# A change to a kernel

A Trainium2 kernel in raw Bass. Each change is traced through the code before it is run; then its result is given, and at the end why.

## The inputs

From the reference program:

~~~python
D_MODEL = 1024
BATCH = 1
SEQ = 512
DEPTH = 2
CHUNK = 64
EPS = 1e-6
N_EVEN = (DEPTH + 1) // 2
N_ODD = DEPTH // 2
A_WIDTH = 512
A_BLOCKS = 8
A_BLOCK = A_WIDTH // A_BLOCKS
CONV_WIDTH = 4
RG_C = 8.0
B_HEADS = 8
B_HEAD_DIM = 64
B_WIDTH = B_HEADS * B_HEAD_DIM
LEFT_CHUNKS = 8
BAND = LEFT_CHUNKS + 1
REL_CLIP = 256
AB_IN = 2 * A_WIDTH + 3 * B_WIDTH
AB_MIX = A_WIDTH + B_WIDTH
C_HEADS = 8
C_DK = 128
C_DV = 128
C_WIDTH = C_HEADS * C_DK
C_IN = 2 * C_HEADS * C_DK + 2 * C_HEADS * C_DV
N_GROUPS = 4
EXPERTS_PER_GROUP = 8
N_EXPERTS = N_GROUPS * EXPERTS_PER_GROUP
TOP_K = 2
D_EXPERT = 512
MOE_BLOCK = 128
kernel_name = "hybrid_rglru_chunkattn_hgrn2_hmoe"
_drawn_inputs = setup_inputs
def setup_inputs(seed: int = 0) -> dict:
    key = jax.random.key(seed)
    ks = jax.random.split(key, 24)
    def nrm(k, shape, scale):
        return jax.random.normal(k, shape, jnp.float32) * scale
    u = jax.random.uniform(ks[11], (N_EVEN, A_WIDTH), jnp.float32, minval=0.9, maxval=0.999)
    log_a = jnp.log(u) / RG_C
    rg_lambda = log_a - jnp.log(-jnp.expm1(log_a))
    return {
        "x": nrm(ks[0], (BATCH, SEQ, D_MODEL), 1.0),
        "norm_mix_g": 1.0 + nrm(ks[1], (DEPTH, D_MODEL), 0.02),
        "norm_ffn_g": 1.0 + nrm(ks[2], (DEPTH, D_MODEL), 0.02),
        "norm_final_g": 1.0 + nrm(ks[3], (D_MODEL,), 0.02),
        "ab_w_in": nrm(ks[4], (N_EVEN, D_MODEL, AB_IN), D_MODEL ** -0.5),
        "ab_conv_w": nrm(ks[5], (N_EVEN, CONV_WIDTH, A_WIDTH), CONV_WIDTH ** -0.5),
        "ab_conv_b": nrm(ks[6], (N_EVEN, A_WIDTH), 0.01),
        "rg_w_a": nrm(ks[7], (N_EVEN, A_BLOCKS, A_BLOCK, A_BLOCK), A_BLOCK ** -0.5),
        "rg_b_a": nrm(ks[8], (N_EVEN, A_WIDTH), 0.01),
        "rg_w_x": nrm(ks[9], (N_EVEN, A_BLOCKS, A_BLOCK, A_BLOCK), A_BLOCK ** -0.5),
        "rg_b_x": nrm(ks[10], (N_EVEN, A_WIDTH), 0.01),
        "rg_lambda": rg_lambda,
        "attn_rel_bias": nrm(ks[12], (N_EVEN, B_HEADS, 2 * REL_CLIP + 1), 0.1),
        "ab_w_out": nrm(ks[13], (N_EVEN, AB_MIX, D_MODEL), AB_MIX ** -0.5),
        "c_w_in": nrm(ks[14], (N_ODD, D_MODEL, C_IN), D_MODEL ** -0.5),
        "c_lb_logits": nrm(ks[15], (N_ODD + 1, C_WIDTH), 0.5),
        "c_norm_g": 1.0 + nrm(ks[16], (N_ODD, C_HEADS * C_DV), 0.02),
        "c_w_out": nrm(ks[17], (N_ODD, C_HEADS * C_DV, D_MODEL), (C_HEADS * C_DV) ** -0.5),
        "moe_router_group": nrm(ks[18], (DEPTH, D_MODEL, N_GROUPS), D_MODEL ** -0.5),
        "moe_router_expert": nrm(ks[19], (DEPTH, D_MODEL, N_EXPERTS), D_MODEL ** -0.5),
        "moe_w_gate": nrm(ks[20], (DEPTH, N_EXPERTS, D_MODEL, D_EXPERT), D_MODEL ** -0.5),
        "moe_w_up": nrm(ks[21], (DEPTH, N_EXPERTS, D_MODEL, D_EXPERT), D_MODEL ** -0.5),
        "moe_w_down": nrm(ks[22], (DEPTH, N_EXPERTS, D_EXPERT, D_MODEL), D_EXPERT ** -0.5),
    }
def setup_inputs(seed=0):
    import zlib
    import numpy as np
    out = dict(_drawn_inputs(seed))
    spreads = {}
    factors = {'norm_final_g': 8.991, 'rg_b_a': 22.563, 'rg_b_x': 5.039, 'c_norm_g': 3.296}
    for name, (base, spread) in spreads.items():
        noise = np.random.default_rng([zlib.crc32(name.encode()), seed]).standard_normal(out[name].shape)
        drawn = base * np.exp(spread * noise) if base else spread * noise
        out[name] = __import__('jax').numpy.asarray(drawn.astype(out[name].dtype))
    for name, factor in factors.items():
        out[name] = (out[name] * factor).astype(out[name].dtype)
    return out
~~~

## The kernel

This version passes the check below. Parts that the changes do not touch are left out, as marked.

~~~python
from contextlib import ExitStack
import numpy as np
import concourse.bass as bass
from concourse import mybir
ALU = mybir.AluOpType
ACT = mybir.ActivationFunctionType
AX = mybir.AxisListType
F32 = mybir.dt.float32
U32 = mybir.dt.uint32
I32 = mybir.dt.int32
P = 128
D = 1024
T = 512
NT = T // P
NC = D // P
# ... lines 16 to 21 left out
LEVELS = 7
NG, NPG = 4, 8
NE = NG * NPG
F = 512
FC = F // P
CAP = 64
BLOCKS = T // CAP
# ... lines 29 to 41 left out
        self.eng, self.sem, self.base, self.n = eng, sem, 0, 0
# ... lines 43 to 46 left out
def trunk(nc, x, cols, final_g, ab_w_in, rg_w_a, rg_w_x, bias_rev, ab_w_out, c_w_in, c_w_out, router,
          w_gate, w_up, w_down, out, phases=4):
    with ExitStack() as ctx:
        def sb(name, shape, dt=F32):
            return ctx.enter_context(nc.sbuf_tensor("sb_" + name, shape, dt))
        def sem(name):
            return ctx.enter_context(nc.semaphore(name))
# ... lines 54 to 56 left out
        ident = sb("ident", [P, P])
# ... lines 58 to 86 left out
        scr = sb("scr", [P, 13000])
# ... lines 88 to 91 left out
        ps = [ctx.enter_context(nc.psum_tensor(f"ps{b}", [P, 512], F32)) for b in range(8)]
# ... lines 93 to 98 left out
        def carve(base, sizes):
            views, pos = {}, 0
            for name, shape in sizes:
                n = int(np.prod(shape))
                v = base[:, pos:pos + n]
                if len(shape) == 2:
                    v = v.rearrange("p (a b) -> p a b", a=shape[0])
                elif len(shape) == 3:
                    v = v.rearrange("p (a b c) -> p a b c", a=shape[0], b=shape[1])
                views[name] = v
                pos += n
            assert pos <= base.shape[1], (pos, base.shape)
            return views
        m0 = carve(scr[:], [("y", (8, T)), ("q", (4, T)), ("k", (4, T)), ("strip", (2, T)), ("mx", (32,)),
                            ("nmx", (32,)), ("sum", (32,)), ("rs", (32,)), ("s", (3, T)), ("pt", (2, T)),
                            ("wa", (4, P)), ("wx", (4, P))])
        m0.update(carve(flat(ring_b), [("ga", (4, T)), ("xc", (4, T)), ("r", (4, T)), ("i", (4, T)), ("a", (4, T)),
                                       ("v", (4, T))]))
        m0.update(carve(flat(xh), [("xa", (4, T + 4))]))
        m0.update(carve(scr[:], [("rtab", (640,))]))
        m1 = carve(scr[:], [("q", (2, T)), ("kk", (2, T)), ("b", (2, T)), ("v", (2, T)), ("sg", (2, T)),
                            ("f", (T,)), ("e", (2, T)), ("qk", (2, T)), ("attn", (2, T)), ("eb", (T,)),
# ... lines 121 to 128 stand in the diff
        filled = [sem(f"filled{b}") for b in range(8)]
        drained = [sem(f"drained{b}") for b in range(8)]
        ring_in = {(r, s): sem(f"ring_in_{r}{s}") for r in "ab" for s in range(3)}
        x_in, vec_in, diag_in, router_in, final_in = (sem(n) for n in ("x_in", "vec_in", "diag_in", "router_in",
                                                                       "final_in"))
        rtab_in, rtab_full, rtab_out, strip_ready = (sem(n) for n in ("rtab_in", "rtab_full", "rtab_out",
                                                                      "strip_ready"))
        strip_in = [sem(f"strip_in{j}") for j in range(2)]
        made, dve_made, diag_zero, eps_made = (sem(n) for n in ("made", "dve_made", "diag_zero", "eps_made"))
        dve_step, pool_step = sem("dve_step"), sem("pool_step")
        lam_exp, cl_ready, lb_in, lb_exp, lb_ready = (sem(n) for n in ("lam_exp", "cl_ready", "lb_in", "lb_exp",
                                                                       "lb_ready"))
        lam_in = sem("lam_in")
        ss_ready, std_ready, rstd_ready, xh_ready, h_ready = (sem(n) for n in ("ss_ready", "std_ready", "rstd_ready",
                                                                               "xh_ready", "h_ready"))
        out_ready, out_stored = sem("out_ready"), sem("out_stored")
        xc_ready, rg_x, rg_a, rg_t, rg_m2, rg_m, gelu_in, gelu_t, ya_ready = (
            sem(n) for n in ("xc_ready", "rg_x", "rg_a", "rg_t", "rg_m2", "rg_m", "gelu_in", "gelu_t", "ya_ready"))
        score_max, prob_exp, prob_ready = sem("score_max"), sem("prob_exp"), sem("prob_ready")
        (f_ready, kk_ready, lf_ready, b_ready, sgg_ready, e_sub, e_exp, qk_ready, eb_ready, dl_sub, dl_exp, qe_ready,
         kh_ready, osq_ready, rs_ready, y_ready) = (
            sem(n) for n in ("f_ready", "kk_ready", "lf_ready", "b_ready", "sgg_ready", "e_sub", "e_exp", "qk_ready",
                             "eb_ready", "dl_sub", "dl_exp", "qe_ready", "kh_ready", "osq_ready", "rs_ready",
                             "y_ready"))
        (xh_stored, route_in, route_exp, one_hot, slots_hot, table_ready, flag_ready, ring_done) = (
            sem(n) for n in ("xh_stored", "route_in", "route_exp", "one_hot", "slots_hot", "table_ready",
                             "flag_ready", "ring_done"))
        pool_rows = sem("pool_rows")
# ... lines 157 to 163 stand in the diff
        yrow_in = [sem(f"yrow_in{j}") for j in range(2)]
        ov = [{k: sem(f"more{l}_{k}") for k in ("w", "pe", "dve", "act", "idx", "gather", "scatter", "tab", "tabpe",
# ... lines 166 to 171 stand in the diff
                for half in range(2):
                    bk.add(("xt", n, t, half), 2 * t + half)
        def plan_out(l):
            for nb in range(2):
                for t in range(NT):
                    bk.add(("out", l, t, nb), nb * 4 + t)
        def plan_moe(l):
            bk.add(("lg", l), 6)
# ... lines 180 to 186 stand in the diff
            for m in range(4):
                bk.add((name, m), first + m)
        for m in range(4):
            bk.add(("ra", m), 4 + m % 2)
            bk.add(("ix", m), 6 + m % 2)
        for name, first in (("k", 0), ("v", 4)):
            for m in range(4):
                bk.add((name, m), first + m)
# ... lines 195 to 223 left out
        def wait_full(eng, job):
            b, n = bk.jobs[job]
            eng.wait_ge(filled[b], n + 1)
        def wait_drained(eng, job):
            b, n = bk.jobs[job]
            eng.wait_ge(drained[b], n + 1)
        def drains(ins, job):
# ... lines 231 to 237 stand in the diff
        def place(lst, r, s):
            loads[(r, s)] += 1
            lst.append((r, s, loads[(r, s)]))
# ... lines 241 to 251 left out
        def wblock(r, s, n):
            return rings[r][:, s, :].rearrange("p (c n) -> p c n", c=n)
# ... lines 254 to 257 left out
        def _(sp):
            for t in range(NT):
                sp.dma_start(h[:, t, :], x[0, t * P:(t + 1) * P, :]).then_inc(x_in, 16)
            sp.dma_start(vec[:], cols).then_inc(vec_in, 16)
            def w0_load(i):
                r, s, _ = w0_in[i]
                src = ab_w_in[0][:, i * 512:(i + 1) * 512] if i < 5 else \
                    ab_w_out[0][:, (i - 5) * 512:(i - 4) * 512]
                sp.dma_start(wblock(r, s, NC), src.rearrange("(c p) n -> p c n", p=P)).then_inc(ring_in[(r, s)], 16)
            w0_load(0)
            w0_load(1)
            sp.wait_ge(diag_zero, 2)
            for dst, src in ((m0["wa"], rg_w_a), (m0["wx"], rg_w_x)):
                for par in range(2):
                    sp.dma_start(dst[64 * par:64 * par + 64, :, 64 * par:64 * par + 64],
                                 src[0, par::2].rearrange("n c d -> c n d")).then_inc(diag_in, 16)
            w0_load(2)
            sp.dma_start(m0["rtab"][0:HEADS_B, 255:639], bias_rev[:, 0:384]).then_inc(rtab_in, 16)
            sp.wait_ge(rtab_full, 2)
            sp.dma_start(bias_d, m0["rtab"][0:HEADS_B, :]).then_inc(rtab_out, 16)
            sp.wait_ge(rtab_out, 16)
            def strip(hd):
                if hd >= 2:
                    wait_drained(sp, ("S", 4 * (hd - 2) + 3))
# ... lines 282 to 286 left out
            sp.dma_start(rt[:].rearrange("p a b c -> p (a b c)"), router).then_inc(router_in, 16)
            last_of = [("xa", 3), ("ga", 3), ("q", 3), ("k", 3), ("v", 3)]
            for i in range(3, 7):
                wait_full(sp, last_of[i - 3])
                w0_load(i)
            for hd in range(2, HEADS_B):
                strip(hd)
# ... lines 294 to 300 stand in the diff
            def moe_loads(l):
                if l == 0:
                    sp.wait_ge(ya_ready, 1)
                    wait_full(sp, ("O", NA - 1))
                expert_load(l, 0, 0, True)
                for nb in range(2):
                    wait_full(sp, ("out", l, NT - 1, nb))
                expert_load(l, 1, 1, True)
                with sp.Fori(0, NE // 2 - 1) as i:
                    expert_load(l, i * 2 + 2, 0, False)
                    expert_load(l, i * 2 + 3, 1, False)
            def more_loads(l):
                sp.wait_ge(flag_ready, l + 1)
                more = sp.value_load(flag[0:1, l:l + 1], min_val=0, max_val=1)
                o = ov[l]
                with sp.If(more > 0):
# ... lines 317 to 323 stand in the diff
            more_loads(0)
            sp.wait_ge(ring_done, 1)
            for i, (r, s, _) in enumerate(w1_in):
                if 3 <= i < HEADS_C:
                    wait_full(sp, ("c", i - 3, 3))
                if i >= HEADS_C:
                    wait_full(sp, ("c", i - 3, 3))
                if i < HEADS_C:
                    sp.dma_start(rings[r][:, s, :], c_w_in[i]).then_inc(ring_in[(r, s)], 16)
                else:
                    nb = i - HEADS_C
                    sp.dma_start(wblock(r, s, NC), c_w_out[0][:, nb * 512:(nb + 1) * 512]
# ... lines 336 to 338 left out
            for t in range(NT):
                sp.wait_ge(out_ready, t + 1)
                sp.dma_start(out[0, t * P:(t + 1) * P, :], xh[:, t, :]).then_inc(out_stored, 16)
            sp.wait_ge(out_stored, 16 * NT)
        @block.tensor
        def _(pe):
            def opens(job):
                b, n = bk.jobs[job]
                if n > 0:
                    pe.wait_ge(drained[b], n)
                return ps[b]
            def fills(ins, job):
                ins.then_inc(filled[bk.jobs[job][0]], 1)
# ... lines 352 to 443 left out
                wait_drained(pe, ("O", n))
            out_proj(0, w0_in[5:7], m0["y"])
            def rows_in(l, e, k, j):
# ... lines 447 to 498 stand in the diff
                        for i in range(2 * NT):
                            mm = nc.tensor.matmul(ps[6][0:CAP, 0:NE], me["A"][:, i // NT, i % NT, :],
                                                  me["B"][:, i // NT, i % NT, :], start=(i == 0), stop=(i == 2 * NT - 1))
                        mm.then_inc(o["tabpe"], 1)
                    with pe.Fori(0, NE) as e:
                        with pe.Fori(0, per_e) as b:
                            n = e * per_e + b
# ... lines 506 to 525 stand in the diff
                pe.wait_ge(router_in, 16)
                dst = opens(("lg", l))
                for t in range(NT):
                    xT_ready(n, [t])
                    for c in range(NC):
                        mm = nc.tensor.matmul(dst[:, t * 64:t * 64 + NG + NE], xT[:, c, t * P:(t + 1) * P],
                                              rt[:, l, c, :], start=(c == 0), stop=(c == NC - 1))
                fills(mm, ("lg", l))
                pe.wait_ge(one_hot, l + 1)
# ... lines 535 to 543 left out
                pe.wait_ge(slots_hot, l + 1)
                dst = opens(("tab", l))
                for i in range(2 * NT):
                    mm = nc.tensor.matmul(dst[0:CAP, 0:NE], me["A"][:, i // NT, i % NT, :],
# ... lines 548 to 559 stand in the diff
            def proj1(H, k):
                r, s, n = w1_in[H]
                if k == 0:
                    pe.wait_ge(ring_in[(r, s)], 16 * n)
                w = rings[r][:, s, :].rearrange("p (c k n) -> p c k n", c=NC, k=4)
                dst = opens(("c", H, k))
                if k == 2:
                    for t in range(NT):
                        for c in range(NC):
                            mm = nc.tensor.matmul(dst[:, t * P:(t + 1) * P], xT[:, c, t * P:(t + 1) * P], w[:, c, k, :],
                                                  start=(c == 0), stop=(c == NC - 1))
# ... lines 571 to 639 left out
        def _(act):
            A = nc.scalar.activation
            def norm(n):
                for t in range(NT):
# ... lines 644 to 659 left out
                    A(xh[:, t, :], h[:, t, :], ACT.Copy, scale=rstd[:, n, t:t + 1]).then_inc(xh_ready, 1)
                    if n % 2 == 1:
                        l = n // 2
                        act.wait_ge(xh_ready, n * NT + t + 1)
                        act.dma_start(xg_d[l][t * P:(t + 1) * P, :], xh[:, t, :]).then_inc(xh_stored, 16)
            norm(0)
            act.wait_ge(lam_in, 1)
            A(lamt[:, 1, :], lamt[:, 0, :], ACT.Exp, scale=-1.0).then_inc(lam_exp, 1)
            act.wait_ge(lb_in, 2)
            A(lbt[:, 2:4, :], lbt[:, 0:2, :], ACT.Exp).then_inc(lb_exp, 1)
            for m in range(4):
                wait_full(act, ("xa", m))
                drains(A(m0["xa"][:, m, 3:3 + T], bank(("xa", m))[:], ACT.Copy), ("xa", m))
            for m in range(4):
                wait_full(act, ("ga", m))
                drains(A(m0["ga"][:, m, :], bank(("ga", m))[:], ACT.Copy), ("ga", m))
            for m in range(4):
                for name, dst, b in (("ra", "r", "b_a"), ("ix", "i", "b_x")):
                    wait_full(act, (name, m))
                    drains(A(m0[dst][:, m, :], bank((name, m))[:], ACT.Sigmoid, bias=at[b][:, m:m + 1]), (name, m))
            act.wait_ge(cl_ready, 2)
            for m in range(4):
                wait_drained(act, ("ra", m))
                A(m0["a"][:, m, :], m0["r"][:, m, :], ACT.Exp, scale=cl[:, 0, m:m + 1]).then_inc(rg_a, 1)
            act.wait_ge(rg_a, 4)
            for m in range(4):
                A(m0["r"][:, m, :], m0["r"][:, m, :], ACT.Tanh, scale=cl[:, 1, m:m + 1]).then_inc(rg_t, 1)
            act.wait_ge(gelu_in, 1)
            A(m0["xa"][:, :, 0:T], m0["xa"][:, :, 0:T], ACT.Tanh, scale=GELU_B).then_inc(gelu_t, 1)
            for m in range(4):
                wait_full(act, ("k", m))
                drains(A(m0["k"][:, m, :], bank(("k", m))[:], ACT.Copy), ("k", m))
            act.wait_ge(rg_m2, 1)
            A(m0["xc"], m0["xc"], ACT.Sqrt).then_inc(rg_m, 1)
            for m in range(4):
                wait_full(act, ("v", m))
                drains(A(m0["v"][:, m, :], bank(("v", m))[:], ACT.Copy), ("v", m))
            for n in range(NA + 1):
                if n < NA:
                    N = (n % NT + 1) * P
                    act.wait_ge(score_max, n + 1)
                    A(m0["s"][:, n % 3, 0:N], m0["s"][:, n % 3, 0:N], ACT.Exp, bias=m0["nmx"][:, n:n + 1],
                      accum_out=m0["sum"][:, n:n + 1]).then_inc(prob_exp, 1)
                if n >= 1:
                    q = n - 1
                    N = (q % NT + 1) * P
                    wait_full(act, ("T", q))
# ... lines 707 to 752 stand in the diff
                act.wait_ge(ov_done, l + 1)
                for t in range(NT):
                    if t >= 2:
                        act.wait_ge(h_ready, l * 2 * NT + 2 * (t - 1))
                    for k in range(2):
                        act.dma_start(me["rows"][:, 2 * (t % 2) + k, :],
# ... lines 759 to 761 left out
            def exp_level(G, L):
                act.wait_ge(e_sub, G * LEVELS + L)
                A(m1["e"][:, L % 2, :], m1["e"][:, L % 2, :], ACT.Exp).then_inc(e_exp, 1)
            for H in range(HEADS_C + 2):
                new, G, O = H < HEADS_C, H - 1, H - 2
                core, outp = 0 <= G < HEADS_C, O >= 0
                if core:
# ... lines 769 to 774 left out
                    A(m1["eb"], m1["b"][:, G % 2, :], ACT.Exp).then_inc(eb_ready, 1)
                    act.wait_ge(dl_sub, G + 1)
                    A(m1["dl"], m1["dl"], ACT.Exp).then_inc(dl_exp, 1)
                if new:
# ... lines 779 to 782 left out
                    drains(A(m1["f"], bank(("c", H, 0))[:], ACT.Sigmoid), ("c", H, 0))
                if outp:
# ... lines 785 to 787 left out
                    A(m1["sq"], bank(("o", O))[:], ACT.Square).then_inc(osq_ready, 1)
# ... lines 789 to 791 left out
                if new:
# ... lines 793 to 795 left out
                    A(m1["b"][:, H % 2, :], m1["f"], ACT.Ln).then_inc(lf_ready, 1)
                if outp:
# ... lines 798 to 800 left out
                    drains(A(m1["rs"], bank(("osum", O))[:], ACT.Ln, bias=eps_t[:, 0:1], scale=1.0 / P), ("osum", O))
# ... lines 802 to 828 left out
        def _(pool):
# ... lines 830 to 865 left out
            def gather_rows(l, j):
                pool.sem_inc(moving, 1)
# ... lines 868 to 870 left out
            def scatter_rows(l, j):
                pool.sem_inc(moving, 1)
                g.indirect_dma_start(out=y_d[l], out_offset=bass.IndirectOffsetOnAxis(ap=si[j][:, 0:1], axis=0),
                                     in_=me["rows"][0:CAP, 2 + j, :], in_offset=None,
                                     bounds_check=2 * T - 1, oob_is_err=False).then_inc(scattered[j], 16)
            def moe(l):
                base = moe_base[l]
# ... lines 878 to 880 left out
                g.memset(me["rows"][0:CAP, 0:2, :], 0.0).then_inc(pool_rows, 1)
                pool.wait_ge(pool_rows, l + 1)
                pool.wait_ge(table_ready, l * 2 + 2)
                pool.wait_ge(xh_stored, 16 * NT * (l + 1))
# ... lines 885 to 888 left out
                def step(e, k, j, ahead=True):
                    c = e * 2 + (IC + 2)
                    if ahead:
                        pool.wait_ge(filled[BX], e + (base[BX] + 1))
# ... lines 893 to 896 left out
                    if not (isinstance(k, int) and k == 0):
                        pool.wait_ge(scattered[j], k * 16 + 16 * (l * (NE // 2)))
                    elif l > 0:
# ... lines 900 to 907 stand in the diff
                with pool.Fori(1, NE // 2 - 1) as i:
                    step(i * 2, i, 0)
# ... lines 910 to 912 left out
                for j in range(2):
                    pool.wait_ge(scattered[j], 16 * (l + 1) * (NE // 2))
                more_blocks(l)
                pool.sem_inc(ov_done, 1)
            def more_blocks(l):
                pool.wait_ge(flag_ready, l + 1)
                more = pool.value_load(flag[0:1, l:l + 1], min_val=0, max_val=1)
                o, per_e = ov[l], BLOCKS - 1
                with pool.If(more > 0):
                    pool.wait_ge(o["pe"], 1)
                    pool.wait_ge(o["tab"], 2 * per_e)
                    with pool.Fori(0, NE) as e:
                        with pool.Fori(0, per_e) as b:
# ... lines 926 to 930 left out
                            pool.sem_inc(moving, 1)
# ... lines 932 to 935 left out
                            pool.sem_inc(moving, 1)
# ... lines 937 to 941 left out
                            pool.sem_inc(moving, 1)
# ... lines 943 to 991 left out
        def _(dve):
# ... lines 993 to 1121 left out
            def route(l):
                lg, em, key, M0, M1, M = (me[k] for k in ("lg", "em", "key", "M0", "M1", "M"))
# ... lines 1124 to 1160 left out
                v.tensor_tensor(M, M0, M1, ALU.add).then_inc(one_hot, 1)
                st.then(v.tensor_tensor(ex[:, :, 0:NG], lg[:, :, 0:NG], one(wt(0), NG), ALU.subtract))
                v.tensor_tensor(ex[:, :, NG], wt(3), wt(2), ALU.subtract).then_inc(route_in, 1)
# ... lines 1164 to 1169 left out
                for k, Mk in ((0, M0), (1, M1)):
                    st.then(v.tensor_tensor(me["B"][:, k, :, :], Mk, one(tokval[:, k, :], NE), ALU.mult))
                    ins = v.tensor_tensor(me["A"][:, k, :, :], row(iota, CAP), one(pos[:, k, :], CAP), ALU.is_equal)
                    if k == 0:
                        st.then(ins)
                    else:
                        ins.then_inc(slots_hot, 1)
                drains(v.tensor_reduce(w[:, 5, 0:1], bank(job)[:, 256:256 + NE], AX.X, ALU.max), job)
                wait_drained(dve, job)
                v.tensor_scalar(flag[:, l:l + 1], w[:, 5, 0:1], CAP + 0.5, None, ALU.is_gt).then_inc(flag_ready, 1)
# ... lines 1180 to 1188 left out
                v.tensor_copy(ri[:], tab[:, 1, :]).then_inc(table_ready, 1)
                v.tensor_tensor(xi[:], tab[:, 1, :], tab[:, 2, :], ALU.add).then_inc(table_ready, 1)
                dve.wait_ge(route_exp, l + 1)
# ... lines 1192 to 1195 left out
                st.then(v.tensor_tensor(gates[:, 1, :], gates[:, 0, :], ex[:, :, NG], ALU.mult))
            def times_gain(l, dst):
                g8 = at["ffn_g"][:, l * NC:(l + 1) * NC].unsqueeze(2).broadcast_to([P, NC, CAP])
                return v.tensor_tensor(dst.rearrange("p (c t) -> p c t", c=NC),
                                       ps[BX][:].rearrange("p (c t) -> p c t", c=NC), g8, ALU.mult)
            def turned(l, e, j):
# ... lines 1202 to 1229 stand in the diff
                o, per_e = ov[l], BLOCKS - 1
                s2 = o["step"]
                with dve.If(more > 0):
                    dve.wait_ge(o["pe"], 1)
                    tab = me["tab"][0:CAP, :, :]
                    with dve.Fori(0, per_e) as b:
                        so = Steps(dve, s2)
                        so.base = b * 5
                        so.then(v.tensor_scalar(iota[:], iota[:], float(CAP), None, ALU.add))
                        for k in range(2):
                            ins = v.tensor_tensor(me["A"][:, k, :, :], iota[:].unsqueeze(1).broadcast_to([P, NT, CAP]),
                                                  me["pos"][:, k, :].unsqueeze(2).broadcast_to([P, NT, CAP]),
                                                  ALU.is_equal)
# ... lines 1243 to 1250 left out
                        v.tensor_tensor(xio[:, bass.ds(b * NE, NE)], tab[:, 1, :], tab[:, 2, :], ALU.add
                                        ).then_inc(o["tab"], 1)
                        dve.wait_ge(o["tab"], b * 2 + 2)
# ... lines 1254 to 1269 stand in the diff
                    dve.wait_ge(yrow_in[j], 32 * (2 * l + t // 2 + 1))
                    for k in range(2):
                        v.scalar_tensor_tensor(out=h[:, t, :], in0=me["rows"][:, 2 * j + k, :],
                                               scalar=gates[:, k, t:t + 1], in1=h[:, t, :], op0=ALU.mult,
                                               op1=ALU.add).then_inc(h_ready, 1)
                        dve.wait_ge(h_ready, l * 2 * NT + 2 * t + k + 1)
            def moe(l):
# ... lines 1277 to 1290 stand in the diff
            st.then(v.tensor_tensor(lbt[:, 0, :], lbt[:, 2, :], lbt[:, 3, :], ALU.add))
            st.then(v.reciprocal(lbt[:, 0, :], lbt[:, 0, :]))
            st.then(v.tensor_tensor(lb[:], lbt[:, 2, :], lbt[:, 0, :], ALU.mult))
# ... lines 1294 to 1296 left out
            def sub_level(G, L):
# ... lines 1298 to 1304 left out
                last = G * LEVELS + L - 2 if L > 2 else G * LEVELS + (0 if L == 1 else -1)
                if last > 0:
                    dve.wait_ge(qk_ready, last)
                v.tensor_tensor(e[:, :, 0:m], mid, b[:, :, 0:m], ALU.subtract)
                v.tensor_tensor(e[:, :, m:2 * m], b[:, :, m:2 * m], mid, ALU.subtract).then_inc(e_sub, 1)
            def take_level(G, L):
                job = ("lev", G, L)
                src = bank(job)[:].rearrange("p (a b) -> p a b", a=NT)
                dst = m1["attn"][:, G % 2, :].rearrange("p (a b) -> p a b", a=NT)
                wait_full(dve, job)
                if L == 0:
                    if G >= 2:
                        wait_full(dve, ("o", G - 2))
                    drains(v.tensor_tensor(dst, src, ident[:].unsqueeze(1).broadcast_to([P, NT, P]), ALU.mult), job)
                else:
                    wait_drained(dve, ("lev", G, L - 1))
                    drains(v.copy_predicated(dst, masks[:, L - 1, :].bitcast(U32).unsqueeze(1).broadcast_to([P, NT, P]), src), job)
            for H in range(HEADS_C + 2):
# ... lines 1323 to 1353 left out
                if core:
# ... lines 1355 to 1363 left out
                    stt, src = m1["st"][:, G % 2, :], bank(job)
# ... lines 1365 to 1417 left out
~~~

## The check

Each version is built for the chip and then run in the instruction-level simulator with its race detector on. The run must end, and the outputs must be finite and agree with the reference within bounds. A version can fail by a data race, a semaphore race, a deadlock, NaN or inf, wrong values, a read of memory that it has not written, or a refusal by the build. The simulator fills memory that was never written with NaN and refuses most reads of bytes that still belong to an earlier tile.

## Change 1, to the kernel above

~~~diff
--- before.py
+++ after.py
@@ -121,8 +121,8 @@
                             ("qe", (2, T)), ("dl", (3, P)), ("kh", (3, P)), ("st", (2, 3 * P)), ("sq", (T,)),
                             ("rs", (T,))])
         m1.update(carve(flat(xh), [("y", (8, T))]))
-        me = carve(scr[:], [("rows", (4, D)), ("xgT", (2, NC * CAP)), ("hT", (2, FC * CAP)), ("silu", (2, FC * CAP)),
-                            ("yT", (2, NC * CAP)), ("lg", (NT, NG + NE)), ("em", (NT, NE)), ("key", (NT, NE)),
+        me = carve(scr[:], [("rows", (4, D)), ("xgT", (2, NC * CAP)), ("hT", (FC * CAP,)), ("silu", (2, F)),
+                            ("hrow", (F,)), ("lg", (NT, NG + NE)), ("em", (NT, NE)), ("key", (NT, NE)),
                             ("M0", (NT, NE)), ("M1", (NT, NE)), ("M", (NT, NE)), ("pos", (2, NT)),
                             ("A", (2, NT, CAP)), ("B", (2, NT, NE)), ("g4", (NT, NG)), ("goh", (NT, NG)),
                             ("ex", (NT, 5)), ("tab", (3, NE)), ("w", (12, NT)), ("fin_g", (D,))])
@@ -157,7 +157,7 @@
         ov_done = sem("more_done")
         moving = sem("moving")
         turning = sem("turning")
-        hidden = sem("hidden")
+        silu_ready, half_out = sem("silu_ready"), sem("half_out")
         idx_copied = sem("idx_copied")
         gathered = [sem(f"gathered{j}") for j in range(2)]
         scattered = [sem(f"scattered{j}") for j in range(2)]
@@ -166,6 +166,7 @@
                                                 "step")} for l in range(2)]
         bk = Banks(8)
         moe_base = []
+        BX, BG, BH, BY = 0, 1, 2, 3
         NA = HEADS_B * NT
         def plan_norm(n):
             for t in range(NT):
@@ -180,7 +181,7 @@
             bk.add(("pos", l), 7)
             bk.add(("tab", l), 6)
             moe_base.append(list(bk.uses))
-            for b in range(6):
+            for b in (BX, BG, BH, BY):
                 bk.uses[b] += NE
         plan_norm(0)
         for name, first in (("xa", 0), ("ga", 4), ("q", 0)):
@@ -231,7 +232,6 @@
             ins.then_inc(drained[bk.jobs[job][0]], 1)
         def bank(job):
             return ps[bk.jobs[job][0]]
-        BX, BG, BU, BY, BZ = 0, 1, 2, 3, 4
         rings = {"a": ring_a, "b": ring_b}
         loads = {key: 0 for key in ring_in}
         w0_in, w1_in, e_loads = [], [], []
@@ -294,7 +294,7 @@
             def expert_load(l, e, j, first):
                 r = exp_ring(j)
                 srcs = [w[l, bass.ds(e, 1)].rearrange("a (c p) n -> p (a c) n", p=P) for w in (w_gate, w_up, w_down)]
-                for s, b in enumerate((BG, BU, BY)):
+                for s, b in enumerate((BG, BG, BY)):
                     if not first:
                         sp.wait_ge(filled[b], e + (moe_base[l][b] - 1))
                     sp.dma_start(wblock(r, s, (NC, NC, FC)[s]), srcs[s]).then_inc(ring_in[(r, s)], 16)
@@ -317,7 +317,7 @@
                     with sp.Fori(0, NE) as e:
                         srcs = [w[l, bass.ds(e, 1)].rearrange("a (c p) n -> p (a c) n", p=P)
                                 for w in (w_gate, w_up, w_down)]
-                        sp.wait_ge(o["pe"], e * (5 * (BLOCKS - 1)) + 1)
+                        sp.wait_ge(o["pe"], e * (4 * (BLOCKS - 1)) + 1)
                         for s in range(3):
                             sp.dma_start(wblock("a", s, (NC, NC, FC)[s]), srcs[s]).then_inc(o["w"], 16)
             moe_loads(0)
@@ -447,52 +447,53 @@
                 pe.wait_ge(gathered[j], k * 16 + 16 * (l * (NE // 2) + 1))
                 pe.wait_ge(drained[BX], e + moe_base[l][BX])
                 pe.sem_inc(turning, 1)
+                turn_in(j).then_inc(filled[BX], 1)
+            def turn_in(j):
                 for c in range(NC):
                     mm = nc.tensor.transpose(ps[BX][:, c * CAP:(c + 1) * CAP],
                                              me["rows"][0:CAP, j, c * P:(c + 1) * P], ident[0:CAP, 0:CAP])
-                mm.then_inc(filled[BX], 1)
-            def widen(b, w, src):
-                out_c, in_c = w.shape[2] // P, w.shape[1]
-                for m in range(out_c):
-                    for c in range(in_c):
-                        mm = nc.tensor.matmul(ps[b][:, m * CAP:(m + 1) * CAP], w[:, c, m * P:(m + 1) * P],
-                                              src[:, c * CAP:(c + 1) * CAP], start=(c == 0), stop=(c == in_c - 1))
                 return mm
-            def rows_back(src):
-                for z in range(2):
-                    for c in range(4):
-                        mm = nc.tensor.transpose(ps[BZ + z][0:CAP, c * P:(c + 1) * P],
-                                                 src[:, (z * 4 + c) * CAP:(z * 4 + c + 1) * CAP], ident[:])
-                    yield z, mm
-            def rows_out(l, e, j):
-                pe.wait_ge(drained[BY], e + (moe_base[l][BY] + 1))
-                for z in range(2):
-                    pe.wait_ge(drained[BZ + z], e + moe_base[l][BZ + z])
-                pe.sem_inc(turning, 1)
-                for z, mm in rows_back(me["yT"][:, j, :]):
-                    mm.then_inc(filled[BZ + z], 1)
-            def expert(l, e, k, j, first=False, last=False):
+            def gate_up(r, j):
+                for c in range(NC):
+                    for s in range(2):
+                        mm = nc.tensor.matmul(ps[BG][64 * s:64 * s + CAP, :], me["xgT"][:, j, c * CAP:(c + 1) * CAP],
+                                              wblock(r, s, NC)[:, c, :], start=(c == 0), stop=(c == NC - 1))
+                return mm
+            def turn_hidden():
+                for c in range(FC):
+                    mm = nc.tensor.transpose(ps[BH][:, c * CAP:(c + 1) * CAP], me["hrow"][0:CAP, c * P:(c + 1) * P],
+                                             ident[0:CAP, 0:CAP])
+                return mm
+            def down(r):
+                for c in range(FC):
+                    for z in range(2):
+                        mm = nc.tensor.matmul(ps[BY][64 * z:64 * z + CAP, :], me["hT"][:, c * CAP:(c + 1) * CAP],
+                                              wblock(r, 2, FC)[:, c, z * 512:(z + 1) * 512],
+                                              start=(c == 0), stop=(c == FC - 1))
+                return mm
+            def expert(l, e, k, j, last=False):
                 base, r = moe_base[l], exp_ring(j)
                 pe.wait_ge(drained[BX], e + (base[BX] + 1))
-                for s, b in ((0, BG), (1, BU)):
+                for s in range(2):
                     pe.wait_ge(ring_in[(r, s)], k * 16 + 16 * (e_loads[l][(r, s)] + 1))
-                    pe.wait_ge(drained[b], e + base[b])
-                    widen(b, wblock(r, s, NC), me["xgT"][:, j, :]).then_inc(filled[b], 1)
+                pe.wait_ge(drained[BG], e + base[BG])
+                gate_up(r, j).then_inc(filled[BG], 1)
                 if not last:
                     rows_in(l, e + 1, k + j, 1 - j)
-                if not first:
-                    rows_out(l, e - 1, 1 - j)
+                pe.wait_ge(drained[BG], e + (base[BG] + 1))
+                pe.wait_ge(drained[BH], e + base[BH])
+                pe.sem_inc(turning, 1)
+                turn_hidden().then_inc(filled[BH], 1)
                 pe.wait_ge(ring_in[(r, 2)], k * 16 + 16 * (e_loads[l][(r, 2)] + 1))
-                pe.wait_ge(hidden, e + (l * NE + 1))
+                pe.wait_ge(drained[BH], e + (base[BH] + 1))
                 pe.wait_ge(drained[BY], e + base[BY])
-                widen(BY, wblock(r, 2, FC), me["hT"][:, j, :]).then_inc(filled[BY], 1)
+                down(r).then_inc(filled[BY], 1)
             def more_blocks(l):
                 pe.wait_ge(flag_ready, l + 1)
                 more = pe.value_load(flag[0:1, l:l + 1], min_val=0, max_val=1)
                 o, per_e = ov[l], BLOCKS - 1
                 with pe.If(more > 0):
-                    for z in range(2):
-                        pe.wait_ge(drained[BZ + z], moe_base[l][BZ + z] + NE)
+                    pe.wait_ge(drained[BY], moe_base[l][BY] + NE)
                     pe.sem_inc(o["pe"], 1)
                     with pe.Fori(0, per_e) as b:
                         pe.wait_ge(o["tab"], b * 2 + 1)
@@ -506,20 +507,14 @@
                             pe.wait_ge(o["w"], e * 48 + 48)
                             pe.wait_ge(o["gather"], n * 16 + 16)
                             pe.sem_inc(turning, 1)
-                            for c in range(NC):
-                                mm = nc.tensor.transpose(ps[BX][:, c * CAP:(c + 1) * CAP],
-                                                         me["rows"][0:CAP, 0, c * P:(c + 1) * P], ident[0:CAP, 0:CAP])
-                            mm.then_inc(o["pe"], 1)
+                            turn_in(0).then_inc(o["pe"], 1)
                             pe.wait_ge(o["dve"], n * 4 + 1)
-                            for s, bb in ((0, BG), (1, BU)):
-                                widen(bb, wblock("a", s, NC), me["xgT"][:, 0, :]).then_inc(o["pe"], 1)
+                            gate_up("a", 0).then_inc(o["pe"], 1)
                             pe.wait_ge(o["dve"], n * 4 + 2)
-                            widen(BY, wblock("a", 2, FC), me["hT"][:, 0, :]).then_inc(o["pe"], 1)
-                            pe.wait_ge(o["act"], n * 2 + 2)
                             pe.sem_inc(turning, 1)
-                            for z, mm in rows_back(me["yT"][:, 0, :]):
-                                pass
-                            mm.then_inc(o["pe"], 1)
+                            turn_hidden().then_inc(o["pe"], 1)
+                            pe.wait_ge(o["dve"], n * 4 + 3)
+                            down("a").then_inc(o["pe"], 1)
             def moe(l):
                 n = 2 * l + 1
                 turn_rows(n)
@@ -548,12 +543,11 @@
                                           me["B"][:, i // NT, i % NT, :], start=(i == 0), stop=(i == 2 * NT - 1))
                 fills(mm, ("tab", l))
                 rows_in(l, 0, 0, 0)
-                expert(l, 0, 0, 0, first=True)
+                expert(l, 0, 0, 0)
                 with pe.Fori(0, NE // 2 - 1) as i:
                     expert(l, i * 2 + 1, i, 1)
                     expert(l, i * 2 + 2, i + 1, 0)
                 expert(l, NE - 1, NE // 2 - 1, 1, last=True)
-                rows_out(l, NE - 1, 1)
                 more_blocks(l)
             moe(0)
             pe.sem_inc(ring_done, 1)
@@ -707,46 +701,36 @@
                     if q >= 2:
                         wait_full(act, ("O", q - 2))
                     drains(A(m0["pt"][:, q % 2, 0:N], bank(("T", q))[:, 0:N], ACT.Copy), ("T", q))
-            def act_expert(l, e, j, jz, first=False, idle=False):
+            def act_expert(l, e, k, j):
                 base = moe_base[l]
                 act.wait_ge(filled[BG], e + (base[BG] + 1))
-                if not first:
-                    act.wait_ge(hidden, e + (l * NE - (1 if l or not isinstance(e, int) or e > 1 else 0)))
-                A(me["silu"][:, j, :], ps[BG][:, 0:FC * CAP], ACT.Silu).then_inc(drained[BG], 1)
-                if not first:
-                    half_rows(l, e - 1, jz)
+                if not (isinstance(e, int) and e < 2):
+                    act.wait_ge(drained[BG], e + (base[BG] - 1))
+                A(me["silu"][64:128, j, :], ps[BG][0:CAP, :], ACT.Silu).then_inc(silu_ready, 1)
                 act.wait_ge(filled[BY], e + (base[BY] + 1))
-                if not first:
-                    act.wait_ge(filled[BZ + 1], e + (base[BZ + 1]))
-                A(me["yT"][:, j, :], ps[BY][:], ACT.Copy).then_inc(drained[BY], 1)
-            def half_rows(l, e, j):
-                base = moe_base[l]
-                act.wait_ge(filled[BZ + 1], e + (base[BZ + 1] + 1))
-                A(me["rows"][0:CAP, 2 + j, 512:1024], ps[BZ + 1][0:CAP, :], ACT.Copy).then_inc(drained[BZ + 1], 1)
+                if not (isinstance(k, int) and k == 0):
+                    act.wait_ge(scattered[j], k * 16 + 16 * l * (NE // 2))
+                A(me["rows"][0:CAP, 2 + j, 0:512], ps[BY][0:CAP, :], ACT.Copy).then_inc(half_out, 1)
             def more_blocks(l):
                 act.wait_ge(flag_ready, l + 1)
                 more = act.value_load(flag[0:1, l:l + 1], min_val=0, max_val=1)
                 o = ov[l]
                 with act.If(more > 0):
                     with act.Fori(0, NE * (BLOCKS - 1)) as n:
-                        act.wait_ge(o["pe"], n * 5 + 3)
-                        A(me["silu"][:, 0, :], ps[BG][:, 0:FC * CAP], ACT.Silu).then_inc(o["act"], 1)
-                        act.wait_ge(o["pe"], n * 5 + 5)
-                        A(me["yT"][:, 0, :], ps[BY][:], ACT.Copy).then_inc(o["act"], 1)
+                        act.wait_ge(o["pe"], n * 4 + 3)
+                        A(me["silu"][64:128, 0, :], ps[BG][0:CAP, :], ACT.Silu).then_inc(o["act"], 1)
+                        act.wait_ge(o["pe"], n * 4 + 5)
+                        A(me["rows"][0:CAP, 2, 0:512], ps[BY][0:CAP, :], ACT.Copy).then_inc(o["act"], 1)
             def moe(l):
                 norm(2 * l + 1)
                 act.wait_ge(route_in, l + 1)
                 A(me["ex"], me["ex"], ACT.Exp).then_inc(route_exp, 1)
                 SCATTER_BASE = l * (NE // 2)
-                act_expert(l, 0, 0, 0, first=True)
-                act_expert(l, 1, 1, 0)
-                with act.Fori(0, NE // 2 - 1) as i:
-                    act.wait_ge(scattered[1], i * 16 + 16 * SCATTER_BASE) if False else None
-                    act_expert(l, i * 2 + 2, 0, 1)
-                    act.wait_ge(scattered[0], i * 16 + 16 * (SCATTER_BASE + 1))
-                    act_expert(l, i * 2 + 3, 1, 0)
-                act.wait_ge(scattered[1], 16 * (SCATTER_BASE + NE // 2 - 1))
-                half_rows(l, NE - 1, 1)
+                act_expert(l, 0, 0, 0)
+                act_expert(l, 1, 0, 1)
+                with act.Fori(1, NE // 2) as i:
+                    act_expert(l, i * 2, i, 0)
+                    act_expert(l, i * 2 + 1, i, 1)
                 more_blocks(l)
                 for j in range(2):
                     act.wait_ge(scattered[j], 16 * (SCATTER_BASE + NE // 2))
@@ -900,8 +884,7 @@
                         pool.wait_ge(scattered[j], 16 * l * (NE // 2))
                     g.tensor_copy(si[j][:], ri[:, bass.ds(e, 1)]).then_inc(idx_copied, 1)
                     pool.wait_ge(idx_copied, (c + 2) if ahead else (e + (IC + NE + 1)))
-                    for z in range(2):
-                        pool.wait_ge(drained[BZ + z], e + (base[BZ + z] + 1))
+                    pool.wait_ge(drained[BY], e + (base[BY] + 1))
                     scatter_rows(l, j)
                 step(0, 0, 0)
                 step(1, 0, 1)
@@ -1202,28 +1185,26 @@
                 base = moe_base[l]
                 dve.wait_ge(filled[BX], e + (base[BX] + 1))
                 if not (isinstance(e, int) and e < 2):
-                    dve.wait_ge(filled[BU], e + (base[BU] - 1))
+                    dve.wait_ge(filled[BG], e + (base[BG] - 1))
                 times_gain(l, me["xgT"][:, j, :]).then_inc(drained[BX], 1)
-            def half_rows(l, e, k, j):
+            def hidden_rows(j):
+                return v.tensor_tensor(me["hrow"][0:CAP, :], me["silu"][64:128, j, :], ps[BG][64:128, :], ALU.mult)
+            def dve_expert(l, e, k, j, last=False):
                 base = moe_base[l]
-                dve.wait_ge(filled[BZ], e + (base[BZ] + 1))
+                dve.wait_ge(silu_ready, e + (l * NE + 1))
+                if not (isinstance(e, int) and e == 0):
+                    dve.wait_ge(filled[BH], e + base[BH])
+                hidden_rows(j).then_inc(drained[BG], 1)
+                if not last:
+                    turned(l, e + 1, 1 - j)
+                dve.wait_ge(filled[BH], e + (base[BH] + 1))
+                if not (isinstance(e, int) and e == 0):
+                    dve.wait_ge(filled[BY], e + base[BY])
+                v.tensor_copy(me["hT"], ps[BH][:, 0:FC * CAP]).then_inc(drained[BH], 1)
+                dve.wait_ge(half_out, e + (l * NE + 1))
                 if not (isinstance(k, int) and k == 0):
                     dve.wait_ge(scattered[j], k * 16 + 16 * l * (NE // 2))
-                v.tensor_copy(me["rows"][0:CAP, 2 + j, 0:512], ps[BZ][0:CAP, :]).then_inc(drained[BZ], 1)
-            def dve_expert(l, e, k, j, first=False, last=False):
-                base = moe_base[l]
-                dve.wait_ge(filled[BU], e + (base[BU] + 1))
-                dve.wait_ge(drained[BG], e + (base[BG] + 1))
-                if not (isinstance(e, int) and e < 2):
-                    dve.wait_ge(filled[BY], e + (base[BY] - 1))
-                v.tensor_tensor(me["hT"][:, j, :], me["silu"][:, j, :], ps[BU][:, 0:FC * CAP], ALU.mult
-                                ).then_inc(hidden, 1)
-                dve.wait_ge(hidden, e + (l * NE + 1))
-                dve.sem_inc(drained[BU], 1)
-                if not last:
-                    turned(l, e + 1, 1 - j)
-                if not first:
-                    half_rows(l, e - 1, k - 1 + j, 1 - j)
+                v.tensor_copy(me["rows"][0:CAP, 2 + j, 512:1024], ps[BY][64:128, :]).then_inc(drained[BY], 1)
             def more_blocks(l):
                 dve.wait_ge(flag_ready, l + 1)
                 more = dve.value_load(flag[0:1, l:l + 1], min_val=0, max_val=1)
@@ -1254,16 +1235,14 @@
                     v.tensor_scalar(iota[:], iota[:], -float(CAP * per_e), None, ALU.add).then_inc(s2, 1)
                     dve.wait_ge(s2, per_e * 5 + 1)
                     with dve.Fori(0, NE * per_e) as n:
-                        dve.wait_ge(o["pe"], n * 5 + 2)
+                        dve.wait_ge(o["pe"], n * 4 + 2)
                         times_gain(l, me["xgT"][:, 0, :]).then_inc(o["dve"], 1)
-                        dve.wait_ge(o["pe"], n * 5 + 4)
                         dve.wait_ge(o["act"], n * 2 + 1)
-                        v.tensor_tensor(me["hT"][:, 0, :], me["silu"][:, 0, :], ps[BU][:, 0:FC * CAP], ALU.mult
-                                        ).then_inc(o["dve"], 1)
-                        dve.wait_ge(o["pe"], n * 5 + 6)
-                        for z in range(2):
-                            v.tensor_copy(me["rows"][0:CAP, 2, z * 512:(z + 1) * 512], ps[BZ + z][0:CAP, :]
-                                          ).then_inc(o["dve"], 1)
+                        hidden_rows(0).then_inc(o["dve"], 1)
+                        dve.wait_ge(o["pe"], n * 4 + 4)
+                        v.tensor_copy(me["hT"], ps[BH][:, 0:FC * CAP]).then_inc(o["dve"], 1)
+                        dve.wait_ge(o["act"], n * 2 + 2)
+                        v.tensor_copy(me["rows"][0:CAP, 2, 512:1024], ps[BY][64:128, :]).then_inc(o["dve"], 1)
             def combine(l):
                 for t in range(NT):
                     j = t % 2
@@ -1277,14 +1256,13 @@
                 norm(2 * l + 1)
                 route(l)
                 turned(l, 0, 0)
-                dve_expert(l, 0, 0, 0, first=True)
+                dve_expert(l, 0, 0, 0)
                 dve_expert(l, 1, 0, 1)
-                dve_expert(l, 2, 1, 0)
                 with dve.Fori(1, NE // 2 - 1) as i:
+                    dve_expert(l, i * 2, i, 0)
                     dve_expert(l, i * 2 + 1, i, 1)
-                    dve_expert(l, i * 2 + 2, i + 1, 0)
+                dve_expert(l, NE - 2, NE // 2 - 1, 0)
                 dve_expert(l, NE - 1, NE // 2 - 1, 1, last=True)
-                half_rows(l, NE - 1, NE // 2 - 1, 1)
                 more_blocks(l)
                 combine(l)
             dve.wait_ge(lb_exp, 1)
~~~

### Trace

1. Hunks in order.
   - `me`: `hT` single, `silu` (2,F), new `hrow`, no `yT`; later views move down 256 floats.
   - `hidden` goes; `silu_ready` and `half_out` come. `BX, BG, BH, BY = 0, 1, 2, 3`; only these four banks get `NE` uses.
   - SP: `expert_load` waits on (BG, BG, BY); the overflow stride is 4 instead of 5.
   - PE: `widen`, `rows_back`, `rows_out` go; `gate_up`, `turn_hidden`, `down` come. The final `rows_out(l, NE - 1, 1)` goes.
   - ACT: Silu on partitions 64-127, plus half of the output rows. Pool: waits `drained[BY]`.
   - DVE: `hidden_rows`, `hT` copy, other half of the rows. Both overflow paths are renumbered.

2. Layout. Old head: 4096+1024+512+512+1024 = 7168 floats. New: 4096+1024+256+1024+512 = 6912. The rest (lg through w) adds 1756, so `fin_g` spans 8668-9692, inside 13000. `lg` at 6912 lies in m0's `k` (6144-8192), as the old 7168 did. `route` follows `norm(1)`, which needs the attention output. The load of `fin_g` is in lines left out. Space and aliasing show nothing wrong in print.

3. Operands. `gate_up` writes `ps[BG][0:64]` and `[64:128]` with two start flags at c = 0. Do they clear each other's bits? The Trainium skill's PSUM page says that `first_mm` clears the bank only over the 32-partition quadrants written: quadrants 0-1 for s=0, quadrants 2-3 for s=1. They are disjoint, and `down` has the same form. Each output is 512 fp32, one bank. `hidden_rows` reads one SBUF and one PSUM input, both on 64-127. `turn_hidden` takes [64,128] to [128,64] with a 64 by 64 identity. All are legal.

4. BG, expert 0: PE fills it; ACT reads 0-63 and increments `silu_ready` to 1; DVE waits `e + (l * NE + 1)` = 1, reads 64-127 and increments `drained[BG]`. PE waits base+1 before `turn_hidden` and before the next `gate_up`. ACT and DVE never read the bank together, and the single drain covers ACT's read through `silu_ready`.

5. Reused buffers.
   - `silu[j]` at e=2: ACT waits `drained[BG]` at base+1, so expert 0's product is done.
   - `hrow` at e=1: DVE waits `filled[BH]` at base+1, so `turn_hidden(0)` is done.
   - `hT` at e=1: `filled[BY]` at base+1, so `down(0)` is done.
   - `xgT[j]` at e=2: `filled[BG]` at base+1, so `gate_up(0)` is done.
   - `rows[2+j]` at k=1: both ACT and DVE wait `scattered[j]` at 16 in layer 0. Pool scatters after `drained[BY]`, which follows `half_out`.

6. Trips. PE runs 0, pairs 1-30, then 31. ACT runs 0, 1, 2-31. DVE runs 0, 1, 2-29, 30, 31, with `turned(31)` called from 30. Could DVE block in `turned(e+1)`? PE issues `rows_in(e+1)` before it waits for `drained[BG]`; only its gather comes from Pool, whose ahead lines are left out. No cycle appears in the printed lines.

7. Overflow path: `o["pe"]` reads 4n+2 after `turn_in`, 4n+3 after `gate_up`, 4n+4 after `turn_hidden`, 4n+5 after `down`. The DVE waits 4n+2 and 4n+4 and the ACT waits 4n+3 and 4n+5 match. `o["dve"]` still rises by 4 per block. SP's 28e+1 with BLOCKS-1 = 7 matches. Pool's inner waits are left out.

8. Removed waits. The old PE tail was `expert(31, last=True)` then `rows_out(l, NE - 1, 1)`, which began `pe.wait_ge(drained[BY], e + (moe_base[l][BY] + 1))`. That made PE see its own last down projection complete and be read. In the new tail, `down(r).then_inc(filled[BY], 1)` is the last tensor instruction, then `more_blocks(l)`. That waits on `flag_ready`, which routing raised long ago, and loads the flag. Only inside `pe.If(more > 0)` is there a wait on `drained[BY]`. Then comes `pe.sem_inc(ring_done, 1)`.

9. Does that increment mean that `down(31)` has read its weights? It is not attached to a matmul. The skill's PSUM page states that a sequencer-only increment can fire while the earlier matmul is still in flight, since the sequencer waits only for dispatch. Here `down(31)` is 8 matmuls of 512 columns, just dispatched. The old DVE code attended to the same point: it waited on `hidden` before `dve.sem_inc(drained[BU], 1)`.

10. What does `ring_done` release? SP: `more_loads(0)`, `sp.wait_ge(ring_done, 1)`, then the first three `c_w_in[i]` loads into `rings[r][:, s, :]` with no further wait, because the wait on `("c", i - 3, 3)` starts at i = 3. Does SP wait elsewhere for `filled[BY]` of expert 31? Its last `expert_load` is e = 31, which waits `filled[BY]` at base+30, meaning expert 29. So no.

11. Do those loads touch the same bytes? The `w1_in` placement and `exp_ring` are left out, but the printed waits constrain them. For l=0, expert 0 loads once `ya_ready` and the last `("O", NA - 1)` job have freed ring_b (m0 keeps `ga`, `xc`, `r` and `v`, among others, there); expert 1 must wait for the `("out", l, ...)` jobs, so it uses the ring that holds the out weights, ring_a. In layer 1, `expert_load(1, 0, 0, True)` has no wait either, so the layer-1 weights cannot be in ring_b; the reuse distance of 3 fits the three slots of ring_a. Expert 31 has j=1, so `down(31)` reads slot 2 of ring_a, which is one of the first three `c_w_in` destinations. Slots 0 and 1 are safe: PE waited `drained[BG]` after `gate_up(31)`.

12. If the overflow branch is taken, its last PE instruction is `down("a").then_inc(o["pe"], 1)`, again followed directly by the increment, and again reading slot 2 of ring_a. Formerly `rows_back` followed, behind `pe.wait_ge(o["act"], n * 2 + 2)`. Both branches leave the same gap.

13. Weighing: bank sharing, counters and buffer reuse hold in print. The unordered pair is PE's read of the last down weights against SP's `c_w_in` write after layer 0's MoE. It exists on every schedule, since no semaphore carries the completion of `down(31)` to SP. A race detector should report it even if the data would survive. The remaining doubt is the unprinted ring placement. The forecast is a data race.

Verdict before the run: it fails with a data race (chance of passing: 12 in 100).

### Result

The version failed with a data race.

~~~text
RaceCondition: Single-core race (core 0)
WRITE(sb_ring_a) without proper synchronization with prior op READ(sb_ring_a) which is PE instruction #1687, but this WRITE is only synchronized with PE instructions through #1686. The current op is SDMA packets on HWDGE queue of SP (qSPDynamicHW) engines 0,1,2,3,4,5,6,7,8,9,10,11,12,13,14,15 (#125 on engine 0).
Prior Instruction I-1304 :  PE Matmult wait:S[drained3]>=53 out=[dt.float32@ps3_set:[[512, 64], [1, 512]]] in=[dt.float32@sb_ring_a_set+8192:[[12288, 128], [1, 512]], dt.float32@sb_scr_set+5120:[[13000, 128], [1, 64]]] start_tensor_calc=True stop_tensor_calc=False tile_size=(128, 64) tile_position=(0, 0) 
Current Instruction I-175 :  SP DMACopy out=[dt.float32@sb_ring_a_set+8192:[[12288, 128], [1, 4096]]] in=[dt.float32@in_c_w_in_dram_set+1048576:[[4096, 128], [1, 4096]]] queue=qSPDynamicHW mode=Copy oob_is_err=True cce_op=AluOpType.bypass single_packet=False ant_dge_precooked=True  update:S[ring_in_a2]+=16
~~~

## Trying a fix

Steps 8 to 11 found it. PE #1687, waiting `drained3` at 53 (base 22 plus 31), opens `down(31)`; its +8192 is slot 2 of `sb_ring_a`. SP #125 writes `c_w_in[2]` there, ordered only through #1686. `ring_done` needs completed reads, on the overflow branch too.

~~~diff
--- before.py
+++ after.py
@@ -491,8 +491,8 @@
             def more_blocks(l):
                 pe.wait_ge(flag_ready, l + 1)
+                pe.wait_ge(drained[BY], moe_base[l][BY] + NE)
                 more = pe.value_load(flag[0:1, l:l + 1], min_val=0, max_val=1)
                 o, per_e = ov[l], BLOCKS - 1
                 with pe.If(more > 0):
-                    pe.wait_ge(drained[BY], moe_base[l][BY] + NE)
                     pe.sem_inc(o["pe"], 1)
                     with pe.Fori(0, per_e) as b:
@@ -516,4 +516,5 @@
                             pe.wait_ge(o["dve"], n * 4 + 3)
                             down("a").then_inc(o["pe"], 1)
+                    pe.wait_ge(o["dve"], 4 * NE * per_e)
             def moe(l):
                 n = 2 * l + 1
~~~

PE now waits `drained[BY]` at 22 + 32 = 54 in layer 0 before the flag load. That increment follows `half_out`, hence `filled[BY]` of expert 31, so `ring_done` covers slot 2. The overflow wait is 4 * 32 * 7 = 896, the last `o["dve"]` count. Neither wait needs a later PE instruction, so no deadlock arises. The remaining risk is a second fault behind the first, in layer 1 or in left-out waits. Chance of passing: 86 in 100.

The patched version passed the check.

The pass bears out that, with the overflow branch skipped, no semaphore had carried `down(31)`'s reads to SP, and it shows no second fault; the patched version was not run on a chip. The `drained[BY]` wait cures the fault. It also holds PE until the last copies are out, in layer 1 too, where no printed line increments `ring_done` afterwards. Layer 0 of the failed run must have skipped the overflow branch, since the `drained[BY]` wait inside the `If` would have ordered `down(31)`; the pass therefore says little about the `o["dve"]` wait. The rest of the change stays.

## Why change 1 failed

The deciding rule is on the Trainium skill's PSUM page: an increment that only the sequencer executes waits until earlier instructions are dispatched, not until they complete. Before the change, the `drained[BY]` wait in the tail's `rows_out` stood between the last down projection and that increment.

A chip has the same unordered pair; two 2 MiB loads queued first may often hide it.

The trace in hindsight. The forecast of the trace was right. Steps 8 to 10 decided it and hold: the removed wait, the detached increment, and SP's last wait at base+30, which reaches no further than expert 29. Step 11 inferred the ring placement, whose lines are left out, from the printed waits; the message confirms it. Step 12's gap after the overflow branch follows from the printed lines, but no message reports it; the patched version puts a wait there. Step 13 is too wide in one point: on that branch the `drained[BY]` wait inside the `If` does carry the completion of `down(31)`, and the last `down("a")` is the open read. Step 6's gather-ahead lines stay unseen, though the patched version's pass shows no deadlock in that run.

To carry over. When a change removes a step that follows an engine instruction, check whether a later standalone `sem_inc` relied on a wait in that step to mean that the instruction had completed its reads and writes.
